# Modulated transformer layer: two FFNs around an attention and SSM mixer

A Trainium2 kernel in Tile, and a series of changes to it. Each change is traced through the code, then its result is given.

Weights arrive by `nc.sync` DMA into four `raw` slots, in the order of `raw_items`. ScalarE and VectorE split each quantum into `w_hi` and `w_lo`, and `nextq` hands the pair to three TensorE matmuls, with splitting kept `AHEAD = 3` quanta in front. Modulation units (`ada_unit`) lie between the weight units: `consume_ada` sums them on VectorE into an `acc` tile (two slots), and `do_cols`, queued in `pe_fill` and called by `fill`, reduces that tile through a PSUM bank. The generator `ssm_prep` is advanced by `pump` during the first FFN, and the attention loop runs heads and SSM steps as events among sixteen gate tiles. Tile sets the semaphores and grants slots at first write; `manual_schedule` keeps instructions in the order of the code.

## The inputs

The reference program's inputs, by name, type and shape:

~~~text
x: float32 [1, 256, 1024]
c: float32 [1, 1024]
w_ada: float32 [1, 1024, 9216]
b_ada: float32 [1, 9216]
norm_ffn1: float32 [1, 1024]
w_ffn1_in: float32 [1, 1024, 5632]
w_ffn1_out: float32 [1, 2816, 1024]
norm_mix: float32 [1, 1024]
w_in: float32 [1, 1024, 4096]
lam_re: float32 [1, 32, 64]
lam_im: float32 [1, 32, 64]
log_dt: float32 [1, 32]
ssm_b_re: float32 [1, 32, 64, 16]
ssm_b_im: float32 [1, 32, 64, 16]
ssm_c_re: float32 [1, 32, 16, 64]
ssm_c_im: float32 [1, 32, 16, 64]
ssm_d: float32 [1, 512]
w_glu: float32 [1, 512, 512]
b_glu: float32 [1, 512]
w_br_att: float32 [1, 512, 1024]
w_br_ssm: float32 [1, 512, 1024]
w_out: float32 [1, 1024, 1024]
norm_ffn2: float32 [1, 1024]
w_ffn2_in: float32 [1, 1024, 5632]
w_ffn2_out: float32 [1, 2816, 1024]
norm_final: float32 [1024]
~~~

## The kernel

This version passes the check below. Parts that the changes do not touch are left out, as marked.

~~~python
import math
from collections import deque
from contextlib import ExitStack
import concourse.bass as bass
import concourse.tile as tile
from concourse import mybir
from concourse._compat import with_exitstack
from concourse.masks import make_identity
F32 = mybir.dt.float32
F32R = mybir.dt.float32r
I32 = mybir.dt.int32
AF = mybir.ActivationFunctionType
ALU = mybir.AluOpType
S = 256
D = 1024
FF = 2816
KD = D // 128
NPAIR = FF // 256
HEADS = 8
SCALE = 0.125
EPS = 1e-6
MAGIC = 12582912.0
NC4 = S // 4
NRAW = 4
NSPLIT = 4
AHEAD = 3
FILL_DELAY = 4
PUMP = 2
HOLD = 2
KTILES = 7
@with_exitstack
def kernel_body(ctx, tc, T, out, dbg=None):
    nc = tc.nc
    ctx.enter_context(tc.manual_schedule())
    const = ctx.enter_context(tc.tile_pool(name="const", bufs=1))
    pool = ctx.enter_context(tc.tile_pool(name="pool", bufs=1))
    psum = ctx.enter_context(tc.tile_pool(name="psum", bufs=1, space=bass.MemoryType.PSUM))
    def bank(i):
        return psum.tile([128, 512], F32, tag=f"bank{i}", name=f"bank{i}")
    def sb(tag, shape, dt=F32, bufs=1, name=None):
        return pool.tile(shape, dt, tag=tag, name=name or tag, bufs=bufs)
    x, w_ada, w_in = T["x"], T["w_ada"][0], T["w_in"][0]
    NFF = FF // 128
    raw_items = []
    quanta = []
    def add_unit(view, srcs, halves):
        raw_items.append(("w", view, srcs))
        for f in halves:
            quanta.append((len(raw_items) - 1, f))
    def in_unit(w, c0):
        add_unit(
            [KD, 256], [(slice(None), w[:, c0:c0 + 256].rearrange("(k p) c -> p k c", p=128))],
            [lambda r: r[:, :, 0:128], lambda r: r[:, :, 128:256]],
        )
    def two_unit(w, c0, c1):
        add_unit(
            [KD, 256],
            [(slice(128 * i, 128 * i + 128), w[:, c:c + 128].rearrange("(k p) c -> p k c", p=128))
             for i, c in enumerate((c0, c1))],
            [lambda r: r[:, :, 0:128], lambda r: r[:, :, 128:256]],
        )
    def row_unit(w, k0):
        add_unit(
            [2, D], [(slice(None), w[k0 * 128:(k0 + 2) * 128, :].rearrange("(k p) c -> p k c", p=128))],
            [lambda r: r[:, 0:1, :], lambda r: r[:, 1:2, :]],
        )
    def ada_unit(v, j):
        raw_items.append(("a", [2, D], [(
            slice(None),
            w_ada[j * 256:(j + 1) * 256, v * D:(v + 1) * D].rearrange("(k p) c -> p k c", p=128),
        )], v, j))
    def ada_block(b):
        raw_items.append(("b", [KD, 256], [
            (slice(128 * n, 128 * n + 128),
             w_ada[:, v * D + b * 128:v * D + (b + 1) * 128].rearrange("(k p) c -> p k c", p=128))
            for n, v in enumerate((1, 0))
        ]))
    def ffn_plan(first):
        if first:
            pairs = [(j, j + 1) for j in range(first, NFF - 1, 2)] + [(NFF - 1,)]
            outs = [2, 4] + [2] * (len(pairs) - 3) + [4]
        else:
            pairs = [(j, j + 1) for j in range(0, NFF, 2)]
            outs = [0] + [2] * (len(pairs) - 1)
# ... lines 85 to 94 left out
    def ffn_units(w_gu, w_down, first, spread):
        spread = deque(spread)
        units = []
        if first:
            fc = first * 128
            for kb in range(KD):
                ada_block(kb)
                src = w_gu[kb * 128:(kb + 1) * 128, :].rearrange("p (g f) -> p g f", g=2)[:, :, 0:fc]
                add_unit([2, fc], [(slice(None), src)], [lambda r: r[:, 0:1, :], lambda r: r[:, 1:2, :]])
        for kind, a in ffn_plan(first) + [("out", o) for o in range(NFF - HOLD, NFF)]:
            if kind == "in":
                if len(a) == 2:
                    units.append(lambda a=a: in_unit(w_gu, a[0] * 128))
                    units.append(lambda a=a: in_unit(w_gu, FF + a[0] * 128))
                else:
                    units.append(lambda a=a: two_unit(w_gu, a[0] * 128, FF + a[0] * 128))
            elif a % 2 == 0:
                units.append(lambda a=a: row_unit(w_down, a))
        total, put, room = len(spread), 0, len(units) - 5
        for n, u in enumerate(units):
            u()
            while put < total and put * room < total * (n + 1):
                ada_unit(*spread.popleft())
                put += 1
    ffn_units(T["w_ffn1_in"][0], T["w_ffn1_out"][0], KTILES, [(v, j) for v in (2, 4, 3) for j in range(4)])
    for j in range(2):
        add_unit(
            [4, 512], [(slice(None), w_in[j * 512:(j + 1) * 512, 1024:1536].rearrange("(k p) c -> p k c", p=128))],
            [lambda r: r[:, 0:2, :], lambda r: r[:, 2:4, :]],
        )
    mix_ada = deque((v, j) for v in (5, 7, 6) for j in range(4))
    def mix_sprinkle(n=1):
        for _ in range(n):
            if mix_ada:
                ada_unit(*mix_ada.popleft())
    def quarter_units(w, n):
        for j in range(n):
            add_unit(
                [4, 512], [(slice(None), w[:, j * 512:(j + 1) * 512].rearrange("(k p) c -> p k c", p=128))],
                [lambda r: r[:, :, 0:256], lambda r: r[:, :, 256:512]],
            )
    for c0 in (1536, 1792, 0, 256, 512, 768):
        in_unit(w_in, c0)
    for j in range(8):
        in_unit(w_in, 2048 + 256 * j)
        mix_sprinkle()
    quarter_units(T["w_glu"][0], 1)
    quarter_units(T["w_br_att"][0], 2)
    quarter_units(T["w_br_ssm"][0], 2)
    for j in range(4):
        row_unit(T["w_out"][0], 2 * j)
        mix_sprinkle(2 if j < 2 else 0)
    assert not mix_ada
    ffn_units(T["w_ffn2_in"][0], T["w_ffn2_out"][0], 0, [(8, j) for j in range(4)])
    state = {"loaded": 0, "split": 0, "q": 0}
    done = set()
    raw_tiles = {}
    split_tiles = {}
    acc = {}
    pe_fill = deque()
    def load():
        while state["loaded"] < len(raw_items) and (state["loaded"] < NRAW or state["loaded"] - NRAW in done):
            i = state["loaded"]
            a, b = raw_items[i][1]
            r = sb("raw", [128, 2048], bufs=NRAW)[:, 0:a * b].rearrange("p (a b) -> p a b", a=a)
            for cs, src in raw_items[i][2]:
                nc.sync.dma_start(out=r[:, :, cs], in_=src)
            raw_tiles[i] = r
            state["loaded"] += 1
    def consume_ada(i):
        v, j = raw_items[i][3:]
# ... lines 166 to 169 left out
        for k in range(2):
            cs = csil[:, 2 * j + k, 0:1]
            if j == 0 and k == 0:
                nc.vector.tensor_scalar(a, r[:, k, :], cs, None, op0=ALU.mult)
            else:
                nc.vector.scalar_tensor_tensor(out=a, in0=r[:, k, :], scalar=cs, in1=a, op0=ALU.mult, op1=ALU.add)
        if j == 3:
            ada_done(v)
    def finish(i):
        done.add(i)
        load()
    def run_ada(i):
        while i < len(raw_items) and raw_items[i][0] == "a" and i not in done:
            consume_ada(i)
            finish(i)
            i += 1
    def ensure_split(q):
        while state["split"] <= min(q, len(quanta) - 1):
            k = state["split"]
            i, view = quanta[k]
            if i not in raw_tiles:
                return
            r = view(raw_tiles[i])
            a, b = r.shape[1:]
            hi = sb("w_hi", [128, 1024], F32R, bufs=NSPLIT)[:, 0:a * b].rearrange("p (a b) -> p a b", a=a)
            lo = sb("w_lo", [128, 1024], F32R, bufs=NSPLIT)[:, 0:a * b].rearrange("p (a b) -> p a b", a=a)
            nc.scalar.copy(hi, r)
            nc.vector.tensor_tensor(out=lo, in0=r, in1=hi.bitcast(F32), op=ALU.subtract)
            split_tiles[k] = (hi, lo)
            state["split"] += 1
            if k + 1 == len(quanta) or quanta[k + 1][0] != i:
                raw_tiles.pop(i)
                finish(i)
                run_ada(i + 1)
    def fill(force=False):
        if pe_fill and (force or pe_fill[0][0] <= state["q"]):
            pe_fill.popleft()[1]()
    def nextq(ahead=AHEAD):
        q = state["q"]
        state["q"] += 1
        ensure_split(q + ahead)
        assert q in split_tiles
        return split_tiles.pop(q)
    def mm3(o, st, mv, first, last):
        nc.tensor.matmul(o, st[0], mv[0], start=first, stop=False)
        nc.tensor.matmul(o, st[0], mv[1], start=False, stop=False)
        nc.tensor.matmul(o, st[1], mv[0], start=False, stop=last)
    rows = [const.tile([n, 128], F32, name=f"rows{i}") for i, n in enumerate((8, 80, 56))]
    nc.scalar.dma_start(out=rows[0], in_=T["c"].rearrange("o (k p) -> (o k) p", p=128))
    nc.scalar.dma_start(out=rows[1][0:72, :], in_=T["b_ada"].rearrange("o (k p) -> (o k) p", p=128))
    nc.scalar.dma_start(out=rows[1][72:80, :], in_=T["norm_ffn1"].rearrange("o (k p) -> (o k) p", p=128))
    xn = [sb(f"ssm_G{t}", [128, D]) for t in range(2)]
    for t in range(2):
        nc.sync.dma_start(out=xn[t], in_=x[0, t * 128:(t + 1) * 128, :])
    load()
    def small_loads():
        r0 = 0
        for nm in ("lam_re", "lam_im"):
            nc.gpsimd.dma_start(out=rows[2][r0:r0 + 16, :], in_=T[nm][0].rearrange("(i g) p -> i (g p)", g=2))
            r0 += 16
        for nm, n in (("norm_mix", 8), ("norm_ffn2", 8), ("ssm_d", 4), ("b_glu", 4)):
            nc.gpsimd.dma_start(out=rows[2][r0:r0 + n, :], in_=T[nm].rearrange("o (k p) -> (o k) p", p=128))
            r0 += n
        nc.gpsimd.dma_start(out=ldt2, in_=T["log_dt"].rearrange("o (i g) -> (o g) i", g=2))
    ident = const.tile([128, 128], F32, name="ident")
    make_identity(nc, ident)
    ones = const.tile([128, 128], F32, name="ones")
    nc.vector.memset(ones, 1.0)
    one1 = ones[:, 0:1]
    mhalf = const.tile([128, 2], F32, name="mhalf")
    nc.vector.memset(mhalf, -0.5)
    csil = const.tile([128, KD, 32], F32, name="csil")
    nc.gpsimd.memset(csil, 0.0)
    xT = const.tile([128, KD, S], F32, name="xT")
    ldt2 = const.tile([2, 16], F32, name="ldt2")
    sel = const.tile([2, 2, 64], F32, name="sel")
    cols0 = const.tile([128, 80], F32, name="cols0")
    cols = const.tile([128, 56], F32, name="cols")
    bada = cols0[:, 0:72].rearrange("p (v k) -> p v k", k=KD)
    ldt = const.tile([128, 16], F32, name="ldt")
    norm_cols = {1: cols0[:, 72:80], 4: cols[:, 32:40], 7: cols[:, 40:48]}
    hbglu = const.tile([128, 4], F32, name="hbglu")
    dq = const.tile([128, 16], F32, name="dq")
    lam_r, lam_i = cols[:, 0:16], cols[:, 16:32]
    def small_inputs():
        p = bank(7)
        nc.tensor.transpose(p[:, 0:56], rows[2], ident[0:56, 0:56])
        nc.tensor.matmul(p[:, 64:80], sel.rearrange("k a b -> k (a b)"), ldt2, start=True, stop=True)
        nc.vector.tensor_copy(cols, p[:, 0:56])
        nc.vector.tensor_copy(ldt, p[:, 64:80])
        nc.vector.tensor_scalar(hbglu, cols[:, 52:56], 0.5, None, op0=ALU.mult)
        dv = dq.rearrange("p (j n) -> p j n", n=4)
        for n in range(4):
            nc.scalar.copy(dv[96:128, :, n], cols[32 * n:32 * n + 32, 48:52])
    ada = {v: const.tile([128, KD], F32, name=f"ada{v}") for v in range(9)}
    def ada_cols(v, p, ks):
        o, b = ada[v][:, ks], bada[:, v, ks]
        if v in norm_cols:
            nc.vector.scalar_tensor_tensor(out=o, in0=p, scalar=1.0, in1=b, op0=ALU.add, op1=ALU.add)
            nc.vector.tensor_tensor(out=o, in0=o, in1=norm_cols[v][:, ks], op=ALU.mult)
        else:
            nc.vector.tensor_tensor(out=o, in0=p, in1=b, op=ALU.add)
            if v % 3 == 2:
                nc.vector.tensor_scalar(o, o, 0.5, None, op0=ALU.mult)
    def ada_done(v):
        a = acc.pop(v)
        def do_cols():
            p = bank(3)
            for k in range(KD):
                nc.tensor.matmul(p[:, k:k + 1], a[:, k * 128:(k + 1) * 128], one1, start=True, stop=True)
            ada_cols(v, p[:, 0:KD], slice(0, KD))
        pe_fill.append((state["q"] + FILL_DELAY, do_cols))
    block_sb = {}
    def ada_block_mm(b):
        i = 2 * b
        r = raw_tiles.pop(i)
        p = bank(7)
        for k in range(KD):
            q = 32 * (k % 4)
            nc.tensor.matmul(
                p[q:q + 32, 0:256], csil[:, k, :], r[:, k, :], start=(k < 4), stop=(k >= 4), tile_position=(0, q)
            )
        finish(i)
        a = sb("acc", [128, 256], bufs=2)
        nc.scalar.copy(a, p[:, 0:256])
        block_sb[b] = a
    def ada_block_cols(b):
        a = block_sb.pop(b)
        p = bank(7)
        for n in range(2):
            nc.tensor.matmul(p[:, n:n + 1], a[:, n * 128:(n + 1) * 128], one1, start=True, stop=True)
        ks = slice(b, b + 1)
        ada_cols(1, p[:, 0:1], ks)
        ada_cols(0, p[:, 1:2], ks)
    def rstd_of(srcs):
        r = sb("rstd", [128, 4], bufs=2)
        for t in range(2):
            nc.vector.tensor_scalar(r[:, t:t + 1], srcs[t], 1.0 / D, EPS, op0=ALU.mult, op1=ALU.add)
        nc.gpsimd.tensor_tensor(out=r[:, 2:4], in0=r[:, 0:2], in1=mhalf, op=ALU.pow)
        return r[:, 2:4]
    def rstd_rows(r, p):
        for t in range(2):
            dg = sb("diag", [128, 128], bufs=2)
            nc.vector.tensor_scalar(dg, ident, r[:, t:t + 1], None, op0=ALU.mult)
            nc.tensor.matmul(p[:, t * 128:(t + 1) * 128], ones, dg, start=True, stop=True)
        return p[:, 0:S]
    def new_h():
        return sb("h_hi", [128, KD, S], F32R), sb("h_lo", [128, KD, S], F32R)
    def make_h(h, l, rb, ks):
        A, B = ada[3 * l + 1], ada[3 * l]
        pend = []
        def low():
            k, t = pend.pop(0)
            nc.vector.scalar_tensor_tensor(
                out=h[1][:, k, :], in0=t, scalar=B[:, k:k + 1], in1=h[0][:, k, :].bitcast(F32),
                op0=ALU.add, op1=ALU.subtract,
            )
# ... lines 327 to 337 left out
    def hk(h, k):
        return h[0][:, k, :], h[1][:, k, :]
    def tile_b(o, w, h, nk, c0=0):
        hi, lo = w
        for k in range(nk):
            mm3(o, (hi[:, k, c0:c0 + 128], lo[:, k, c0:c0 + 128]), hk(h, k), k == 0, k == nk - 1)
    def out_banks():
        bs = [bank(4 + j) for j in range(4)]
        return [bs[j // 2][:, (j % 2) * S:(j % 2) * S + S] for j in range(KD)]
    def proj_mm(ob, w, a, j, first, last):
        mm3_o = ob[j]
        wj = (w[0][:, 0, j * 128:(j + 1) * 128], w[1][:, 0, j * 128:(j + 1) * 128])
        nc.tensor.matmul(mm3_o, wj[0], a[0], start=first and j % 2 == 0, stop=False)
        nc.tensor.matmul(mm3_o, wj[0], a[1], start=False, stop=False)
        nc.tensor.matmul(mm3_o, wj[1], a[0], start=False, stop=last and j % 2 == 1)
# ... lines 353 to 355 left out
        def col():
            j, sq = todo.popleft()
            for t in range(2):
                nc.tensor.matmul(
                    sums[t][:, 0:1], sq[:, t * 128:(t + 1) * 128], one1, start=(j == 0), stop=(j == KD - 1)
                )
            if each:
                each(j)
# ... lines 364 to 382 left out
    def act_tile(g):
        return sb(f"a{g % 5}", [128, 2, 2, S], F32R)
    def ffn_evac(dst, pg, pu, n):
        s = sb("silu", [128, 2, S], bufs=1)[:, 0:n, :]
        nc.scalar.activation(s, pg, AF.Silu)
        f = sb("act_f", [128, 2, S], bufs=1)[:, 0:n, :]
        nc.vector.tensor_tensor(out=f, in0=s, in1=pu, op=ALU.mult)
        nc.scalar.copy(dst[:, :, 0, :], f)
        nc.vector.tensor_tensor(out=dst[:, :, 1, :], in0=f, in1=dst[:, :, 0, :].bitcast(F32), op=ALU.subtract)
# ... lines 392 to 459 left out
    def small(name, shape=P16):
        return const.tile(list(shape), F32, name=name)
    scr_n = iter(range(1000))
    def tt(o, a, b, op):
        nc.vector.tensor_tensor(out=o, in0=a, in1=b, op=op)
    def stt(o, a, s, b, op0, op1):
        nc.vector.scalar_tensor_tensor(out=o, in0=a, scalar=s, in1=b, op0=op0, op1=op1)
    def ts1(o, a, s0, op0, s1=None, op1=None):
        if op1 is None:
            nc.vector.tensor_scalar(o, a, s0, None, op0=op0)
        else:
            nc.vector.tensor_scalar(o, a, s0, s1, op0=op0, op1=op1)
    def scratch(n):
        return [const.tile(P16, F32, name=f"scr{next(scr_n)}") for _ in range(n)]
# ... lines 474 to 496 left out
    PI_A = 3.140625
    PI_B = 0.0009670257568359375
    PI_C = 6.277114152908325e-07
# ... lines 500 to 531 left out
    def together(*gens):
        gens = list(gens)
        while gens:
            for g in list(gens):
                if next(g, gens) is gens:
                    gens.remove(g)
                else:
                    yield
    def cmul(o_r, o_i, a_r, a_i, b_r, b_i, tmp):
        tt(o_r, a_r, b_r, ALU.mult)
        tt(tmp, a_i, b_i, ALU.mult)
        yield
        tt(o_i, a_r, b_i, ALU.mult)
        tt(o_r, o_r, tmp, ALU.subtract)
        yield
        tt(tmp, a_i, b_r, ALU.mult)
        tt(o_i, o_i, tmp, ALU.add)
        yield
    def csq(o_r, o_i, a_r, a_i):
        t, = scratch(1)
        tt(t, a_i, a_i, ALU.mult)
        stt(o_i, a_r, 2.0, a_i, ALU.mult, ALU.mult)
        tt(o_r, a_r, a_r, ALU.mult)
        tt(o_r, o_r, t, ALU.subtract)
    b_buf = sb("kT", [128, 3, 16, 16])
    b_raw, ptmp = [b_buf[:, 0], b_buf[:, 1]], b_buf[:, 2]
    pc_buf = sb("qT", [128, 4, 16, 16])
    pcs = [[pc_buf[:, 2 * i], pc_buf[:, 2 * i + 1]] for i in range(2)]
    c_raw = [sb(n, [128, 4, 2, 64]) for n in ("ssm_Pr", "ssm_Pi")]
    def ssm_loads():
        for i, nm in enumerate(("ssm_b_re", "ssm_b_im")):
            nc.sync.dma_start(out=b_raw[i], in_=T[nm][0].rearrange("(i g) p c -> (g p) i c", g=2))
        for i, nm in enumerate(("ssm_c_re", "ssm_c_im")):
            nc.sync.dma_start(out=c_raw[i][:, :, 0, :], in_=T[nm][0].rearrange("(j g) c p -> (g c) j p", g=8))
            nc.gpsimd.tensor_copy(c_raw[i][:, :, 1, :], c_raw[i][:, :, 0, :])
    def bc(a, n):
        return a.unsqueeze(2).to_broadcast([128, 16, n])
    def ssm_prep():
        dt, mag, ang, si, co = (small(n) for n in ("dt", "mag", "ang", "si", "co"))
        a_r, a_i, f_r, f_i = (small(n) for n in ("a_r", "a_i", "f_r", "f_i"))
        small_inputs()
        ssm_loads()
        yield
        yield from exp_exact(dt, ldt)
        tt(mag, lam_r, dt, ALU.mult)
        tt(ang, lam_i, dt, ALU.mult)
        yield
        yield from together(exp_exact(mag, mag), sincos(si, co, ang))
        t, k, r, p = scratch(4)
        tt(a_r, mag, co, ALU.mult)
        tt(t, lam_r, lam_r, ALU.mult)
        tt(a_i, mag, si, ALU.mult)
        tt(k, lam_i, lam_i, ALU.mult)
# ... lines 585 to 593 left out
        tt(f_r, f_r, p, ALU.add)
        yield
        tt(mag, mag, mag, ALU.mult)
        tt(f_i, f_i, k, ALU.subtract)
        tt(f_r, f_r, t, ALU.mult)
        yield
        tt(mag, mag, mag, ALU.mult)
        tt(f_i, f_i, t, ALU.mult)
        R = sb("ssm_R", [128, 16, NC4])
        yield
        yield
        nc.scalar.copy(R, bc(mag, NC4))
        nc.gpsimd.memset(R[:, :, 0:1], 0.0)
        ssm["R"] = R
        yield
        Gp = [sb(f"big{i}", [128, 16, 4, 2, 16]) for i in range(2)]
        for g in Gp:
            nc.gpsimd.memset(g, 0.0)
        pw = pcs
        def place(dst, tau, srcs):
            for d, s in zip(dst, srcs):
                for g in range(2):
                    nc.scalar.copy(d[64 * g:64 * g + 64, :, tau, g, :], s[64 * g:64 * g + 64])
        cur = pw[0]
        yield from cmul(cur[0], cur[1], b_raw[0], b_raw[1], bc(f_r, 16), bc(f_i, 16), ptmp)
        for n in range(1, 4):
            nxt = pw[n % 2]
            yield from cmul(nxt[0], nxt[1], cur[0], cur[1], bc(a_r, 16), bc(a_i, 16), ptmp)
            place(Gp, 4 - n, cur)
            cur = nxt
            yield
        yield
        place(Gp, 0, cur)
        prep_ok[0] = False
        yield
        yield
        Cm = [sb(f"v{i}", [128, 16, 2, 16]) for i in range(2)]
        Cc = pcs[1]
        for m in Cm:
            nc.gpsimd.memset(m, 0.0)
        for i in range(2):
            p = bank(3)
            for j in range(4):
                nc.tensor.transpose(
                    p[:, j * 128:(j + 1) * 128], c_raw[i][:, j].rearrange("p a b -> p (a b)"), ident
                )
            pv = p.rearrange("p (i g c) -> p i g c", g=2, c=16)
            for g in range(2):
                rs = slice(64 * g, 64 * g + 64)
                for d in (Cc[i][rs], Cm[i][rs, :, g, :]):
                    nc.scalar.activation(d, pv[rs, :, g, :], AF.Copy, scale=-1.0 if i else 1.0)
            yield
        G = [sb(f"ssm_G{i}", [128, 16, 128]) for i in range(2)]
        for i in range(2):
            for q in range(4):
                p = bank(2 + q % 2)
                for n in range(4):
                    nc.tensor.transpose(
                        p[:, n * 128:(n + 1) * 128],
                        Gp[i][:, 4 * q + n].rearrange("p t g c -> p (t g c)"), ident,
                    )
                nc.scalar.copy(
                    G[i][:, 4 * q:4 * q + 4, :].rearrange("p a b -> p (a b)"), p
                )
                yield
        ssm["G"] = G
        p = bank(3)
        for i in range(16):
            for n in range(2):
                nc.tensor.matmul(
                    p[:, i * 32:(i + 1) * 32],
                    Gp[n][:, i].rearrange("p t g c -> p (t g c)"),
                    Cm[n][:, i].rearrange("p g c -> p (g c)"),
                    start=(n == 0), stop=(n == 1),
                )
        L = sb("ssm_L", [128, 16, 4, 32])
        nc.gpsimd.memset(L, 0.0)
        pq = p.rearrange("p (i c) -> p i c", c=32)
        k0 = sb("ssm_U", [128, 16, 32])
        hi = slice(96, 128)
        tt(k0[hi], ident[hi, 96:128].unsqueeze(1).to_broadcast([32, 16, 32]),
           dq[hi].unsqueeze(2).to_broadcast([32, 16, 32]), ALU.mult)
        tt(k0[hi], k0[hi], pq[hi], ALU.add)
        for t0 in range(4):
            rs = slice(32 * t0, 32 * t0 + 32)
            for t1 in range(t0, 4):
                s = 3 - (t1 - t0)
                src = k0[hi] if s == 3 else pq[32 * s:32 * s + 32]
                nc.scalar.copy(L[rs, :, t1, :], src)
        ssm["L"] = L
        yield
        H = [sb(f"big{i}", [128, 16, 4, 2, 16]) for i in range(2)]
        for h in H:
            nc.gpsimd.memset(h, 0.0)
            yield
        yield
# ... lines 690 to 707 left out
        E = [(si, co)]
# ... lines 709 to 714 left out
        Pi = sb("ssm_Pi", [128, 16, NC4])
        tm = Cm[0].rearrange("p i g c -> p i (g c)")
        nc.gpsimd.memset(Pr[:, :, 0:1], 1.0)
        nc.gpsimd.memset(Pi[:, :, 0:1], 0.0)
        yield
        k = 1
# ... lines 721 to 730 left out
    dist = const.tile([128, S], F32, name="dist")
    def attn_consts():
        di = sb("dist_i", [128, S], I32)
        nc.gpsimd.iota(di, pattern=[[-1, S]], base=128, channel_multiplier=1)
        nc.vector.tensor_copy(dist, di)
        nc.gpsimd.affine_select(
            out=dist, in_=dist, compare_op=ALU.is_ge, fill=1.0e32, base=128,
            pattern=[[-1, S]], channel_multiplier=1,
        )
    colp = bank(7)
    nc.tensor.transpose(colp[:, 0:8], rows[0], ident[0:8, 0:8])
    nc.scalar.activation(csil[:, :, 0:1], colp[:, 0:8].unsqueeze(2), AF.Silu)
    small_loads()
    nc.gpsimd.memset(sel, 1.0)
    nc.gpsimd.affine_select(
        out=sel, in_=sel, compare_op=ALU.is_equal, fill=0.0, base=0, pattern=[[-1, 2], [0, 64]], channel_multiplier=1
    )
    ss = const.tile([128, 2], F32, name="ss0")
    for t in range(2):
        nc.scalar.activation(sb(f"big{t}", [128, D]), xn[t], AF.Square, accum_out=ss[:, t:t + 1])
    r0 = rstd_of([ss[:, t:t + 1] for t in range(2)])
    for j in range(4):
        p = bank(j)
        for n in range(2):
            for t in range(2):
                k = 2 * j + n
                nc.tensor.transpose(
                    p[:, n * S + t * 128:n * S + (t + 1) * 128], xn[t][:, k * 128:(k + 1) * 128], ident
                )
        dst = xT[:, 2 * j:2 * j + 2, :].rearrange("p a b -> p (a b)")
        if j % 2:
            nc.scalar.copy(dst, p)
        else:
            nc.vector.tensor_copy(dst, p)
    colp = bank(7)
    nc.tensor.transpose(colp[:, 0:80], rows[1], ident[0:80, 0:80])
    nc.vector.tensor_copy(cols0, colp[:, 0:80])
    rb0 = sb("at_bias", [128, S])
    nc.vector.tensor_copy(rb0, rstd_rows(r0, bank(4)))
    prep = ssm_prep()
    h = new_h()
    def step1():
        fill()
        pump(PUMP)
    def pump(n, early=False):
        for _ in range(n):
            if prep_ok[0] or not early:
                next(prep, None)
    def prepare(kb, i):
        if i == 2:
            ada_block_mm(kb)
        if i == 5:
            ada_block_cols(kb)
            make_h(h, 0, rb0, (kb,))
        if i == 7:
            ensure_split(2 * kb)
        if i == 9:
            ensure_split(2 * kb + 1)
        if i > 2 and kb > 1:
            pump(2, True)
    r = ffn(h, ada[2], KTILES, step1, prepare)
    for _ in prep:
        pass
    attn_consts()
    while pe_fill:
        fill(True)
    rb = rstd_rows(r, bank(2))
    h = new_h()
    make_h(h, 1, rb, range(KD))
    vb = [bank(0), bank(1)]
    vt = [sb(f"v{t}", [128, 512]) for t in range(2)]
    for q in range(4):
        w = nextq()
        for kk in range(2):
            k = 2 * q + kk
# ... lines 806 to 808 left out
    for t in range(2):
        nc.scalar.copy(vt[t], vb[t])
    U = sb("ssm_U", [128, 16, NC4 + 1])
    nc.gpsimd.memset(U[:, :, 0:1], 0.0)
    for j in range(4):
        p = bank(4 + j)[:, 0:S]
        tile_b(p, nextq(), h, KD)
        fill()
        pv = p.rearrange("p (c t) -> p t c", t=4)
        for n in range(4):
            for t in range(4):
                o = U[32 * t:32 * t + 32, 4 * j + n, 1:NC4 + 1]
                i_ = pv[32 * n:32 * n + 32, t, :]
                if t < 2:
                    nc.scalar.copy(o, i_)
                else:
                    nc.vector.tensor_copy(o, i_)
    qT = sb("qT", [128, 4, S])
    kT = sb("kT", [128, 4, S])
    S_b = {}
    def s_mm(f):
        S_b[f] = (bank(2), bank(3))
        for i in range(8):
            for n in range(2):
                nc.tensor.matmul(
                    S_b[f][n][:, i * 64:(i + 1) * 64], ssm["G"][n][:, 8 * f + i, :],
                    U[:, 8 * f + i, 0:NC4], start=True, stop=True,
                )
    Xs = {}
# ... lines 838 to 884 left out
    yg = {}
    def gelu(f):
        if f == 0:
            yt = sb("a2", [128, 4, S])
# ... lines 889 to 902 left out
    pv_b = {}
    def qk_mm(hd):
        j, o = hd // 2, 64 * (hd % 2)
        p = bank(0)
        sc_b[hd] = p
        nc.tensor.matmul(p[:, 0:128], qT[o:o + 64, j, 0:128], kT[o:o + 64, j, 0:128], start=True, stop=True)
        nc.tensor.matmul(p[:, 128:384], qT[o:o + 64, j, 128:256], kT[o:o + 64, j, :], start=True, stop=True)
    def softmax(hd):
        p = sc_b.pop(hd)
        bt = sb("at_bias", [128, S])
        nc.scalar.mul(bt, dist, -(2.0 ** -(hd + 1)) / SCALE)
        if not at_s:
            at_s.append(sb("a4", [128, 2, 512]))
        s = at_s[0][:, hd % 2, 0:384]
        st = sb("at_st", [128, 8], bufs=2)
        e = sb("at_e", [128, 384], bufs=2)
        regs = [(slice(0, 128), slice(128, 256)), (slice(128, 384), slice(0, 256))]
        for n, (r, b) in enumerate(regs):
            nc.vector.tensor_tensor_reduce(
                out=s[:, r], in0=bt[:, b], in1=p[:, r], scale=1.0, scalar=-3.0e38,
                op0=ALU.add, op1=ALU.max, accum_out=st[:, n:n + 1],
            )
        nc.vector.tensor_scalar(st[:, 2:4], st[:, 0:2], -SCALE, None, op0=ALU.mult)
        for n, (r, b) in enumerate(regs):
            nc.scalar.activation(
                e[:, r], s[:, r], AF.Exp, bias=st[:, 2 + n:3 + n], scale=SCALE, accum_out=st[:, 4 + n:5 + n]
            )
        nc.vector.reciprocal(st[:, 6:8], st[:, 4:6])
        for n, (r, b) in enumerate(regs):
            nc.vector.tensor_scalar(e[:, r], e[:, r], st[:, 6 + n:7 + n], None, op0=ALU.mult)
        pn[hd] = e
    pts = {}
    def p_t(hd):
        e = pn.pop(hd)
        p = bank(1)
        for n in range(3):
            nc.tensor.transpose(p[:, n * 128:(n + 1) * 128], e[:, n * 128:(n + 1) * 128], ident)
        t = sb(("silu", "act_f")[hd % 2], [128, 384])
        nc.scalar.copy(t[:, 0:256], p[:, 0:256])
        nc.scalar.copy(t[:, 256:384], p[:, 256:384])
        pts[hd] = t
    def pv_mm(hd):
        j, o = hd // 2, 64 * (hd % 2)
        if hd % 2 == 0:
            pv_b[j] = bank(7)
        p = pv_b[j]
        t = pts.pop(hd)
        if not ya:
            ya.extend(sb(n, [128, 4, S], F32R) for n in ("ssm_Pr", "ssm_Pi"))
        cs = slice(hd * 64, hd * 64 + 64)
        nc.tensor.matmul(p[o:o + 64, 0:256], vt[0][:, cs], t[:, 0:256], start=True, stop=False)
        nc.tensor.matmul(p[o:o + 64, 128:256], vt[1][:, cs], t[:, 256:384], start=False, stop=True)
        if hd % 2 == 1:
            pp = pv_b.pop(j)[:, 0:S]
            nc.scalar.copy(ya[0][:, j, :], pp)
            nc.vector.tensor_tensor(out=ya[1][:, j, :], in0=pp, in1=ya[0][:, j, :].bitcast(F32), op=ALU.subtract)
    for j in range(4):
        p = bank(4 + j)[:, 0:S]
        tile_b(p, nextq(), h, KD)
        nc.scalar.copy(qT[:, j, :], p)
        if j == 1:
            s_mm(0)
    sg = [scan(0), scan(1)]
    for j in range(4):
        p = bank(4 + j)[:, 0:S]
        tile_b(p, nextq(), h, KD)
        nc.scalar.copy(kT[:, j, :], p)
        if j < 3:
            next(sg[0], None)
        if j == 1:
            s_mm(1)
    gt = [sb(f"ssm_G{i}", [128, KD, S]) for i in range(2)]
    events = {}
    def at(n, f, *a):
        events.setdefault(n, []).append((f, a))
    for hd in range(8):
        at(hd, qk_mm, hd)
        at(hd, softmax, hd)
        at(hd + 2, p_t, hd)
        at(hd + 3, pv_mm, hd)
    at(0, lambda: next(sg[1], None))
    at(1, lambda: next(sg[1], None))
    at(2, lambda: next(sg[1], None))
    at(2, y_mm, 0)
    at(5, y_mm, 1)
    at(12, gelu, 0)
    at(13, gelu, 1)
    for n in range(16):
        g, j = divmod(n, 8)
        p = bank(4 + n % 3)[:, 0:S]
        tile_b(p, nextq(), h, KD)
        nc.scalar.activation(gt[g][:, j, :], p, AF.Tanh, scale=0.5)
        for f, a in events.get(n, []):
            f(*a)
        if n >= 14:
            fill()
    yy = (sb("h_hi", [128, KD, S], F32R), sb("h_lo", [128, KD, S], F32R))
    yh = [y[:, 0:4, :] for y in yy]
    ys = [y[:, 4:8, :] for y in yy]
    for j in range(4):
        nc.scalar.copy(yh[0][:, j, :], yg[j])
        nc.vector.tensor_tensor(out=yh[1][:, j, :], in0=yg[j], in1=yh[0][:, j, :].bitcast(F32), op=ALU.subtract)
    def glu():
        for q in range(2):
            p = bank(2 + q)
            w = nextq()
            tgs = sb(f"a{q}", [128, 2, S])
            for c in range(2):
                tile_b(p[:, c * S:(c + 1) * S], w, yh, 4, c * 128)
            for c in range(2):
                j = 2 * q + c
# ... lines 1014 to 1021 left out
    for q in range(4):
        p = bank(4 + q)
        w = nextq()
        for c in range(2):
            tile_b(p[:, c * S:(c + 1) * S], w, ya, 4, c * 128)
        fill()
        p3 = p.rearrange("p (a b) -> p a b", a=2)
        stt(m1[:, 2 * q:2 * q + 2, :], gt[0][:, 2 * q:2 * q + 2, :], 1.0, p3, ALU.add, ALU.mult)
    mg = (sb("big1", [128, KD, S], F32R), sb("ssm_L", [128, KD, S], F32R))
    for q in range(4):
        p = bank(4 + q)
        w = nextq()
        for c in range(2):
            tile_b(p[:, c * S:(c + 1) * S], w, ys, 4, c * 128)
        fill()
        p3 = p.rearrange("p (a b) -> p a b", a=2)
        js = slice(2 * q, 2 * q + 2)
        mt = sb(f"a{3 + q % 2}", [128, 2, S])
        stt(mt, gt[1][:, js, :], 1.0, p3, ALU.add, ALU.mult)
        tt(m1[:, js, :], m1[:, js, :], mt, ALU.add)
        nc.scalar.copy(mg[0][:, js, :], m1[:, js, :])
        tt(mg[1][:, js, :], m1[:, js, :], mg[0][:, js, :].bitcast(F32), ALU.subtract)
    ob = out_banks()
    for k in range(KD - HOLD):
        w = nextq()
        for j in range(KD):
            proj_mm(ob, w, (mg[0][:, k, :], mg[1][:, k, :]), j, k == 0, False)
        fill()
    while pe_fill:
        fill(True)
    ws = [nextq(ahead=NSPLIT - 1 - i) for i in range(HOLD)]
    ks = range(KD - HOLD, KD)
    r = proj_tail(ob, ws, [(mg[0][:, k, :], mg[1][:, k, :]) for k in ks], ada[5], False)
    while pe_fill:
        fill(True)
    rb = rstd_rows(r, bank(2))
    h = new_h()
    make_h(h, 2, rb, range(KD))
    nf = sb("big0", [128, D])
    nc.gpsimd.dma_start(out=nf, in_=T["norm_final"].unsqueeze(0).to_broadcast([128, D]))
    fb = {}
    def each(j):
        if j == 0:
            for t in range(2):
                for c in range(2):
                    fb[t, c] = bank((0, 1, 4, 5)[2 * t + c])
        for t in range(2):
            nc.tensor.transpose(
                fb[t, j // 4][:, (j % 4) * 128:(j % 4 + 1) * 128], xT[:, j, t * 128:(t + 1) * 128], ident
            )
    r = ffn(h, ada[8], 0, fill, each=each)
    for t in range(2):
        o = sb(("ssm_Pr", "ssm_Pi")[t], [128, D])
# ... lines 1075 to 1078 left out
_INS = ["x", "c", "w_ada", "b_ada", "norm_ffn1", "w_ffn1_in", "w_ffn1_out", "norm_mix", "w_in",
# ... lines 1080 to 1082 left out
_OUTS = [((1, 256, 1024), "float32")]
def kernel(**inputs):
# ... lines 1085 to 1091 left out
    for name in _INS:
        a = _np.ascontiguousarray(inputs[name])
        arrays[f"in_{name}_dram"] = a
        args[name] = nc.dram_tensor(f"in_{name}_dram", a.shape, _mybir.dt.from_np(a.dtype), kind="ExternalInput").ap()
    outs = []
    for i, (shape, dtype) in enumerate(_OUTS):
        dt = _mybir.dt.from_np(_np.dtype(dtype))
        outs.append(nc.dram_tensor(f"out_{i}_dram", shape, dt, kind="ExternalOutput").ap())
# ... lines 1100 to 1104 left out
~~~

## The check

Each version is built for the chip and then run in the instruction-level simulator with its race detector on. The run must end, and the outputs must be finite and agree with the reference within bounds. A version can fail by a data race (a PSUM bank conflict among them), a semaphore race, a deadlock, NaN or inf, wrong values, a read of memory that it has not written, or a refusal by the build. The simulator fills memory that was never written with NaN and refuses most reads of bytes that still belong to an earlier tile. Tile gives a tile its slot at its first write; tiles of one tag take their slots in the order in which the code first writes them, while other ready work may be reordered; a deadlock over slots is found when the kernel is built.

## Change 1, to the kernel above

~~~diff
--- before.py
+++ after.py
@@ -26,12 +26,12 @@
 AHEAD = 3
 FILL_DELAY = 4
 PUMP = 2
+MIX_ADA = (0, 0, 1, 1, 1, 1, 1, 1, 1, 1, 1, 1, 1, 1)
 HOLD = 2
 KTILES = 7
 @with_exitstack
 def kernel_body(ctx, tc, T, out, dbg=None):
     nc = tc.nc
-    ctx.enter_context(tc.manual_schedule())
     const = ctx.enter_context(tc.tile_pool(name="const", bufs=1))
     pool = ctx.enter_context(tc.tile_pool(name="pool", bufs=1))
     psum = ctx.enter_context(tc.tile_pool(name="psum", bufs=1, space=bass.MemoryType.PSUM))
@@ -133,20 +133,20 @@
                 [4, 512], [(slice(None), w[:, j * 512:(j + 1) * 512].rearrange("(k p) c -> p k c", p=128))],
                 [lambda r: r[:, :, 0:256], lambda r: r[:, :, 256:512]],
             )
-    for c0 in (1536, 1792, 0, 256, 512, 768):
+    for n, c0 in enumerate((1536, 1792, 0, 256, 512, 768)):
         in_unit(w_in, c0)
+        mix_sprinkle(MIX_ADA[n])
     for j in range(8):
         in_unit(w_in, 2048 + 256 * j)
-        mix_sprinkle()
+        mix_sprinkle(MIX_ADA[6 + j])
     quarter_units(T["w_glu"][0], 1)
     quarter_units(T["w_br_att"][0], 2)
     quarter_units(T["w_br_ssm"][0], 2)
     for j in range(4):
         row_unit(T["w_out"][0], 2 * j)
-        mix_sprinkle(2 if j < 2 else 0)
     assert not mix_ada
     ffn_units(T["w_ffn2_in"][0], T["w_ffn2_out"][0], 0, [(8, j) for j in range(4)])
-    state = {"loaded": 0, "split": 0, "q": 0}
+    state = {"loaded": 0, "split": 0, "q": 0, "bank": 3}
     done = set()
     raw_tiles = {}
     split_tiles = {}
@@ -274,7 +274,7 @@
     def ada_done(v):
         a = acc.pop(v)
         def do_cols():
-            p = bank(3)
+            p = bank(state["bank"])
             for k in range(KD):
                 nc.tensor.matmul(p[:, k:k + 1], a[:, k * 128:(k + 1) * 128], one1, start=True, stop=True)
             ada_cols(v, p[:, 0:KD], slice(0, KD))
@@ -566,6 +566,7 @@
             nc.gpsimd.tensor_copy(c_raw[i][:, :, 1, :], c_raw[i][:, :, 0, :])
     def bc(a, n):
         return a.unsqueeze(2).to_broadcast([128, 16, n])
+    Gp = [sb(f"big{i}", [128, 16, 4, 2, 16]) for i in range(2)]
     def ssm_prep():
         dt, mag, ang, si, co = (small(n) for n in ("dt", "mag", "ang", "si", "co"))
         a_r, a_i, f_r, f_i = (small(n) for n in ("a_r", "a_i", "f_r", "f_i"))
@@ -606,9 +607,6 @@
         nc.gpsimd.memset(R[:, :, 0:1], 0.0)
         ssm["R"] = R
         yield
-        Gp = [sb(f"big{i}", [128, 16, 4, 2, 16]) for i in range(2)]
-        for g in Gp:
-            nc.gpsimd.memset(g, 0.0)
         pw = pcs
         def place(dst, tau, srcs):
             for d, s in zip(dst, srcs):
@@ -658,14 +656,23 @@
                 yield
         ssm["G"] = G
         p = bank(3)
-        for i in range(16):
+        for j in range(4):
             for n in range(2):
-                nc.tensor.matmul(
-                    p[:, i * 32:(i + 1) * 32],
-                    Gp[n][:, i].rearrange("p t g c -> p (t g c)"),
-                    Cm[n][:, i].rearrange("p g c -> p (g c)"),
-                    start=(n == 0), stop=(n == 1),
-                )
+                for q in range(4):
+                    nc.tensor.matmul(
+                        p[32 * q:32 * q + 32, j * 128:(j + 1) * 128],
+                        Cm[n][:, 4 * j + q].rearrange("p g c -> p (g c)"),
+                        Gp[n][:, 4 * j + q].rearrange("p t g c -> p (t g c)"),
+                        start=(n == 0), stop=(n == 1), tile_position=(0, 32 * q),
+                    )
+        kt = b_buf.rearrange("p a b c -> p (a b c)")[:, 0:512]
+        nc.scalar.copy(kt, p)
+        yield
+        yield
+        p = bank(2)
+        for j in range(4):
+            nc.tensor.transpose(p[:, j * 128:(j + 1) * 128], kt[:, j * 128:(j + 1) * 128], ident)
+        yield
         L = sb("ssm_L", [128, 16, 4, 32])
         nc.gpsimd.memset(L, 0.0)
         pq = p.rearrange("p (i c) -> p i c", c=32)
@@ -747,7 +754,7 @@
     )
     ss = const.tile([128, 2], F32, name="ss0")
     for t in range(2):
-        nc.scalar.activation(sb(f"big{t}", [128, D]), xn[t], AF.Square, accum_out=ss[:, t:t + 1])
+        nc.scalar.activation(sb("ssm_L", [128, D]), xn[t], AF.Square, accum_out=ss[:, t:t + 1])
     r0 = rstd_of([ss[:, t:t + 1] for t in range(2)])
     for j in range(4):
         p = bank(j)
@@ -767,6 +774,8 @@
     nc.vector.tensor_copy(cols0, colp[:, 0:80])
     rb0 = sb("at_bias", [128, S])
     nc.vector.tensor_copy(rb0, rstd_rows(r0, bank(4)))
+    for g in Gp:
+        nc.gpsimd.memset(g, 0.0)
     prep = ssm_prep()
     h = new_h()
     def step1():
@@ -787,7 +796,7 @@
         if i == 9:
             ensure_split(2 * kb + 1)
         if i > 2 and kb > 1:
-            pump(2, True)
+            pump(1, True)
     r = ffn(h, ada[2], KTILES, step1, prepare)
     for _ in prep:
         pass
@@ -973,20 +982,22 @@
             s_mm(1)
     gt = [sb(f"ssm_G{i}", [128, KD, S]) for i in range(2)]
     events = {}
+    state["bank"] = 1
     def at(n, f, *a):
         events.setdefault(n, []).append((f, a))
     for hd in range(8):
-        at(hd, qk_mm, hd)
-        at(hd, softmax, hd)
-        at(hd + 2, p_t, hd)
-        at(hd + 3, pv_mm, hd)
+        n = 2 * hd - (hd > 6)
+        at(n, qk_mm, hd)
+        at(n, softmax, hd)
+        at(n + 1, p_t, hd)
+        at(n + 2, pv_mm, hd)
     at(0, lambda: next(sg[1], None))
     at(1, lambda: next(sg[1], None))
     at(2, lambda: next(sg[1], None))
     at(2, y_mm, 0)
     at(5, y_mm, 1)
-    at(12, gelu, 0)
-    at(13, gelu, 1)
+    at(8, gelu, 0)
+    at(9, gelu, 1)
     for n in range(16):
         g, j = divmod(n, 8)
         p = bank(4 + n % 3)[:, 0:S]
@@ -994,8 +1005,7 @@
         nc.scalar.activation(gt[g][:, j, :], p, AF.Tanh, scale=0.5)
         for f, a in events.get(n, []):
             f(*a)
-        if n >= 14:
-            fill()
+        fill()
     yy = (sb("h_hi", [128, KD, S], F32R), sb("h_lo", [128, KD, S], F32R))
     yh = [y[:, 0:4, :] for y in yy]
     ys = [y[:, 4:8, :] for y in yy]
@@ -1041,6 +1051,7 @@
         tt(m1[:, js, :], m1[:, js, :], mt, ALU.add)
         nc.scalar.copy(mg[0][:, js, :], m1[:, js, :])
         tt(mg[1][:, js, :], m1[:, js, :], mg[0][:, js, :].bitcast(F32), ALU.subtract)
+    state["bank"] = 3
     ob = out_banks()
     for k in range(KD - HOLD):
         w = nextq()
~~~

The change drops `manual_schedule`, issues the `mix_ada` units earlier, lets `do_cols` choose its bank, zeroes `Gp` before `ssm_prep`, rebuilds the matmul behind `L` through `kt`, and respaces the attention events. Two things are to be checked: whether `pq` holds the same values in the same layout after `kt` and the transposes, and whether `do_cols` and `p_t` can share `bank(1)` in the attention loop.

The old matmul put `Gp`ᵀ·`Cm` for `i` at columns `i*32`, with rows (t g c). The new one puts its transpose at partitions `32 * q`, columns `j * 128`, with i = 4j + q. Transposing `kt` block `j` gives rows (t g c) and column 128j + 32q + c = 32i + c, the old layout. The Trainium skill ("PSUM — Partial Sum Buffer") states that a start flag clears bits only in the bank and quadrants written. Each `q` owns one quadrant, where n=0 then n=1 of one `j` finish before the next start. `kt` covers the two `b_raw` planes, last read by the first `cmul`.

`do_cols` reads `state["bank"]` when called, so it takes `bank(1)` in the loop. It issues eight matmuls, and `ada_cols` reads the result in the same call. `p_t` likewise issues three transposes and two copies. The calls of `do_cols` fall after n=0 and n=8, those of `p_t` at 1, 3, …, 13 and 14. In code order every `bank(1)` tile has its last read before the next first write, and the `acc` slot that v=6 takes at n=6 is that of v=5, freed after n=0.

Verdict: it passes the check.

Result: the version passed the check.

## Change 2, on top of change 1

~~~diff
--- before.py
+++ after.py
@@ -796,7 +796,7 @@
         if i == 9:
             ensure_split(2 * kb + 1)
         if i > 2 and kb > 1:
-            pump(1, True)
+            pump(2, True)
     r = ffn(h, ada[2], KTILES, step1, prepare)
     for _ in prep:
         pass
@@ -982,7 +982,6 @@
             s_mm(1)
     gt = [sb(f"ssm_G{i}", [128, KD, S]) for i in range(2)]
     events = {}
-    state["bank"] = 1
     def at(n, f, *a):
         events.setdefault(n, []).append((f, a))
     for hd in range(8):
~~~

The change advances `ssm_prep` by two steps instead of one per `pump` call in `prepare`, and leaves `state["bank"]` at 3 during the attention loop. Two things are to be checked: whether each `bank(3)` tile of `do_cols` can get its slot beside those of `s_mm` and `y_mm`, and whether the faster `pump` keeps every tile of `ssm_prep` valid until its last read.

`s_mm(1)` takes `bank(3)` in the `kT` loop, and its `scan` steps are called at n=0 to 2. `y_mm` is called at n=2 and 5, `gelu` at 8 and 9. `do_cols` for v=5 is called after n=0, for v=7 after n=8. No `manual_schedule` is in force, so a `do_cols` tile that finds the bank occupied waits while other ready work goes on. Its results are read after the loop, by the `proj_tail` call with `ada[5]` and by `make_h(h, 2, rb, range(KD))`. The slot of v=5 serves v=6 at n=6, but the `scan` steps that its `do_cols` waits for work on the results of `s_mm(1)`, issued before the loop, and need no gate weight. The slot of v=7 is wanted by nobody in the loop, so the wait closes no circle.

`pump` moves the same generator steps earlier without changing their order. `small_inputs` writes and reads its `bank(7)` tile inside one step. The `bank(3)` and `bank(2)` tiles stand after `prep_ok[0] = False`, where early calls stop. The later `kT`, `qT` and `v0`/`v1` tiles are written after `for _ in prep:` has drained the generator.

Verdict: it passes the check.

Result: the version passed the check.

## Change 3, on top of change 1

~~~diff
--- before.py
+++ after.py
@@ -32,6 +32,7 @@
 @with_exitstack
 def kernel_body(ctx, tc, T, out, dbg=None):
     nc = tc.nc
+    ctx.enter_context(tc.manual_schedule())
     const = ctx.enter_context(tc.tile_pool(name="const", bufs=1))
     pool = ctx.enter_context(tc.tile_pool(name="pool", bufs=1))
     psum = ctx.enter_context(tc.tile_pool(name="psum", bufs=1, space=bass.MemoryType.PSUM))
@@ -146,7 +147,7 @@
         row_unit(T["w_out"][0], 2 * j)
     assert not mix_ada
     ffn_units(T["w_ffn2_in"][0], T["w_ffn2_out"][0], 0, [(8, j) for j in range(4)])
-    state = {"loaded": 0, "split": 0, "q": 0, "bank": 3}
+    state = {"loaded": 0, "split": 0, "q": 0}
     done = set()
     raw_tiles = {}
     split_tiles = {}
@@ -274,7 +275,7 @@
     def ada_done(v):
         a = acc.pop(v)
         def do_cols():
-            p = bank(state["bank"])
+            p = bank(3)
             for k in range(KD):
                 nc.tensor.matmul(p[:, k:k + 1], a[:, k * 128:(k + 1) * 128], one1, start=True, stop=True)
             ada_cols(v, p[:, 0:KD], slice(0, KD))
@@ -754,7 +755,7 @@
     )
     ss = const.tile([128, 2], F32, name="ss0")
     for t in range(2):
-        nc.scalar.activation(sb("ssm_L", [128, D]), xn[t], AF.Square, accum_out=ss[:, t:t + 1])
+        nc.scalar.activation(sb(f"big{t}", [128, D]), xn[t], AF.Square, accum_out=ss[:, t:t + 1])
     r0 = rstd_of([ss[:, t:t + 1] for t in range(2)])
     for j in range(4):
         p = bank(j)
@@ -774,8 +775,6 @@
     nc.vector.tensor_copy(cols0, colp[:, 0:80])
     rb0 = sb("at_bias", [128, S])
     nc.vector.tensor_copy(rb0, rstd_rows(r0, bank(4)))
-    for g in Gp:
-        nc.gpsimd.memset(g, 0.0)
     prep = ssm_prep()
     h = new_h()
     def step1():
@@ -982,7 +981,6 @@
             s_mm(1)
     gt = [sb(f"ssm_G{i}", [128, KD, S]) for i in range(2)]
     events = {}
-    state["bank"] = 1
     def at(n, f, *a):
         events.setdefault(n, []).append((f, a))
     for hd in range(8):
@@ -1005,7 +1003,8 @@
         nc.scalar.activation(gt[g][:, j, :], p, AF.Tanh, scale=0.5)
         for f, a in events.get(n, []):
             f(*a)
-        fill()
+        if n >= 11:
+            fill()
     yy = (sb("h_hi", [128, KD, S], F32R), sb("h_lo", [128, KD, S], F32R))
     yh = [y[:, 0:4, :] for y in yy]
     ys = [y[:, 4:8, :] for y in yy]
@@ -1051,7 +1050,6 @@
         tt(m1[:, js, :], m1[:, js, :], mt, ALU.add)
         nc.scalar.copy(mg[0][:, js, :], m1[:, js, :])
         tt(mg[1][:, js, :], m1[:, js, :], mg[0][:, js, :].bitcast(F32), ALU.subtract)
-    state["bank"] = 3
     ob = out_banks()
     for k in range(KD - HOLD):
         w = nextq()
~~~

The change restores `manual_schedule`, fixes `do_cols` on `bank(3)`, returns the Square scratch to `big0` and `big1`, removes the memset loop over `Gp`, and calls `fill` from `n >= 11`. Two things are to be checked: whether every element of `Gp` is written before the transposes and matmuls read it, and whether each `acc` slot is released by `do_cols` before a later `consume_ada` needs it.

`place` writes `d[64 * g:64 * g + 64, :, tau, g, :]`, so each partition of `Gp` gets 16·4·16 = 1024 of its 2048 elements. The transposes read all of them. With the memset loop gone the other half is never written. That is a fault the simulator would meet, but a slot deadlock is found earlier, at the build.

Count gate quanta as 16 + n. The last unit of v=5 is consumed in the `kT` loop, and v=7 starts there, so two `acc` slots are held. `nextq` at n=6 splits quantum 25 and starts v=6: its VectorE `tensor_scalar` needs a third slot. The first call to free one is `do_cols` for v=5, and `if n >= 11:` delays that call to n=11.

`manual_schedule` keeps code order. TensorE must first finish `tile_b` of n=10, on quantum 26. That quantum's `lo` is issued by `nextq` at n=7, on VectorE behind the waiting `tensor_scalar`. VectorE waits for `do_cols`, `do_cols` waits behind n=10, and n=10 waits for VectorE: deadlock.

Verdict: it deadlocks.

Result: the version deadlocked.

~~~text
DeadlockException: Deadlock detected!
Tile acc_3968 (needed by I-3969, InstTensorScalarPtr from kernel.py::174) is waiting for a slot of tag 'acc' (without tag= or offset=, a tile's tag is its name) of pool 'pool' (bufs=2); all of that tag's slots are held by acc_3209, acc_3554.
Tile raw_3971 (needed by I-3972, InstDMACopy from kernel.py::162) is waiting for a slot of tag 'raw' (without tag= or offset=, a tile's tag is its name) of pool 'pool' (bufs=4); all of that tag's slots are held by raw_3730, raw_3849, raw_3853, raw_3966.
If the tiles on a line above must be live at the same time, raise bufs= for their tag or give some of them another tag.
  line 1109, in kernel: with _tile.TileContext(nc) as tc:
~~~

## Change 4, on top of change 1

~~~diff
--- before.py
+++ after.py
@@ -1005,7 +1005,8 @@
         nc.scalar.activation(gt[g][:, j, :], p, AF.Tanh, scale=0.5)
         for f, a in events.get(n, []):
             f(*a)
-        fill()
+        if n >= 14:
+            fill()
     yy = (sb("h_hi", [128, KD, S], F32R), sb("h_lo", [128, KD, S], F32R))
     yh = [y[:, 0:4, :] for y in yy]
     ys = [y[:, 4:8, :] for y in yy]
@@ -1051,7 +1052,6 @@
         tt(m1[:, js, :], m1[:, js, :], mt, ALU.add)
         nc.scalar.copy(mg[0][:, js, :], m1[:, js, :])
         tt(mg[1][:, js, :], m1[:, js, :], mg[0][:, js, :].bitcast(F32), ALU.subtract)
-    state["bank"] = 3
     ob = out_banks()
     for k in range(KD - HOLD):
         w = nextq()
~~~

The change calls `fill` in the attention loop only from `n >= 14`, and leaves `state["bank"]` at 1 from that loop to the end. Two things are to be checked: whether each `acc` slot can be released by `do_cols` in time for the next `consume_ada` that needs it, and whether `do_cols` can take `bank(1)` in the second `ffn` without disturbing a tile still in use.

In the code, v=5 and v=7 hold both `acc` slots when `nextq` at n=6 starts v=6, and `do_cols` for v=5 is called only after n=14. No `manual_schedule` binds VectorE and TensorE to that order. That `do_cols` needs its finished `acc` tile, `one1` and `bank(1)`, which the tag order gives it after `p_t(7)`. The eight heads read `qT`, `kT`, `dist` and `vt`, all written before the loop, and use `bank(0)`, `bank(1)` and `bank(7)`. None of them reads a gate weight. So with the weight stream stopped behind v=6 the heads still finish, `do_cols` runs, and the slot comes free.

In the second `ffn`, `do_cols` for v=8 writes its `bank(1)` tile and reads it in `ada_cols` within one call. With `bufs=1` the slot passes to it only after the earlier occupant's last read. `ffn_evac`, which reads gate and up tiles, needs no `ada` column, so that read does not wait for the `do_cols` of v=8. The `bank(1)` tile in `each` belongs to the tail, after `ada[8]` exists.

Verdict: it passes the check.

Result: the version passed the check.

## Change 5, on top of change 1

~~~diff
--- before.py
+++ after.py
@@ -32,6 +32,7 @@
 @with_exitstack
 def kernel_body(ctx, tc, T, out, dbg=None):
     nc = tc.nc
+    ctx.enter_context(tc.manual_schedule())
     const = ctx.enter_context(tc.tile_pool(name="const", bufs=1))
     pool = ctx.enter_context(tc.tile_pool(name="pool", bufs=1))
     psum = ctx.enter_context(tc.tile_pool(name="psum", bufs=1, space=bass.MemoryType.PSUM))
@@ -607,6 +608,9 @@
         nc.gpsimd.memset(R[:, :, 0:1], 0.0)
         ssm["R"] = R
         yield
+        Gp = [sb(f"big{i}", [128, 16, 4, 2, 16]) for i in range(2)]
+        for g in Gp:
+            nc.gpsimd.memset(g, 0.0)
         pw = pcs
         def place(dst, tau, srcs):
             for d, s in zip(dst, srcs):
~~~

The change restores `manual_schedule` and, inside `ssm_prep`, allocates and zeroes a second pair of `Gp` tiles under the tags `big0` and `big1`, keeping the earlier pair and its memsets. Two things are to be checked: whether the inner `Gp` tiles can take the slots of the outer ones before `place` writes them, and whether program order lets `do_cols` free each `acc` slot before `consume_ada` needs it.

The outer `Gp` tiles are written by one GPSIMD memset each, before `prep = ssm_prep()`. Inside the generator the name `Gp` is now local, so `place`, the transposes and the matmuls use the inner tiles and nothing reads the outer ones. The inner memsets come later in code, also on GPSIMD, and take `big0` and `big1` once the outer memsets are finished. They cover all 2048 elements per partition before `place` overwrites half of them.

Count gate quanta as 16 + n. The last unit of v=5 is consumed when `nextq` takes quantum 12, so its `do_cols` is due at 13 + `FILL_DELAY` = 17, which `fill` reaches at the end of n=0. v=7 finishes at n=4 and is due at 25, the end of n=8. v=6 makes its first write at n=6, six iterations after the slot of v=5 was released. `do_cols` uses `bank(1)` there: after n=0, before `p_t(0)`, and after n=8, between `p_t(3)` and `p_t(4)`. Code order releases each of these slots before its next first write.

Verdict: it passes the check.

Result: the version passed the check.
